# A change to a kernel

A Trainium2 kernel in raw Bass. Each change is traced through the code before it is run; then its result is given, and at the end why.

## The inputs

From the reference program:

~~~python
D_MODEL = 1024
BATCH = 1
SEQ = 512
DEPTH = 2
HEAD_DIM = 64
N_EVEN = (DEPTH + 1) // 2
N_ODD = DEPTH // 2
NORM_EPS = 1e-6
D_FF = ((8 * D_MODEL // 3 + 255) // 256) * 256
POOL_WINDOWS = (2, 4, 8, 16)
POOL_GROUPS = len(POOL_WINDOWS)
POOL_WIDTH = D_MODEL // 4
POOL_GC = POOL_WIDTH // POOL_GROUPS
ATTN_Q_HEADS = (3 * D_MODEL // 4) // HEAD_DIM
ATTN_KV_HEADS = ATTN_Q_HEADS // 3
GQA_GROUP = ATTN_Q_HEADS // ATTN_KV_HEADS
WINDOW = 128
ATTN_BLOCK = 128
ROPE_THETA = 10000.0
EVEN_IN = POOL_WIDTH + (ATTN_Q_HEADS + 2 * ATTN_KV_HEADS) * HEAD_DIM
EVEN_MIX = POOL_WIDTH + ATTN_Q_HEADS * HEAD_DIM
CONV_CH = D_MODEL // 2
CONV_K = 31
SSM_INNER = D_MODEL
SSM_HEAD_DIM = 64
SSM_HEADS = SSM_INNER // SSM_HEAD_DIM
SSM_GROUPS = 4
SSM_STATE = 128
SSM_CONV = 4
SSM_CHUNK = 128
SSM_XBC = SSM_INNER + 2 * SSM_GROUPS * SSM_STATE
ODD_IN = 2 * CONV_CH + SSM_INNER + SSM_XBC + 2 * SSM_HEADS
ODD_MIX = CONV_CH + SSM_INNER
GRID_W = 64
Q_BLOCK = 128
EPS = 1e-6
def setup_inputs(seed=0):
    out = dict(first_inputs(seed))
    for name, value in second_inputs(seed + 1).items():
        if name != "x":
            out[name + "_2"] = value
    return out
def setup_inputs(seed=0):
    import zlib
    import numpy as np
    out = dict(_drawn_inputs(seed))
    spreads = {}
    factors = {'ev_sink': 8.0,
     'cv_ln_b': 4.383,
     'ssm_conv_b': 2.782,
     'q_norm_g_2': 7.412,
     'k_norm_g_2': 7.501,
     'q_a_norm_g_2': 5.779}
    for name, (base, spread) in spreads.items():
        noise = np.random.default_rng([zlib.crc32(name.encode()), seed]).standard_normal(out[name].shape)
        drawn = base * np.exp(spread * noise) if base else spread * noise
        out[name] = jnp.asarray(drawn.astype(out[name].dtype))
    for name, factor in factors.items():
        out[name] = (out[name] * factor).astype(out[name].dtype)
    return out
~~~

## The kernel

This version passes the check below. Parts that the changes do not touch are left out, as marked.

~~~python
from contextlib import ExitStack
import concourse.bass as bass
import numpy as np
from concourse import mybir
P = 128
S = 512
D = 1024
KD = D // P
F = 2816
NF = F // P
EPS = 1e-6
RING = 6
# ... lines 13 to 15 left out
SUMS_B, SPREAD_B = 1, 3
SHORT = ("even", "odd", "mix2")
PIECES = 4
PIECE = 256
OPEN, WHOLE = 3, 2
FIRST = OPEN + WHOLE
SUM_K, FACTOR_K = 0, 4
DOWN = (8, 8, 6)
ACCS = 5
STAT, SPREAD = 5, 6
TURNED, HEADS = 5, (4, 7)
BEHIND = 3
F2 = 4096
NH = F2 // 2 // P
HD = 64
NEG = -1e30
POOL_W, Q_HEADS, KV_HEADS = 256, 12, 4
EVEN_PAIRS = [(0, 3), (1, 4), (2, 5), (6, 9), (7, 10), (8, 11)]
EVEN_ORDER = [("lin", 0), ("lin", 1), ("lin", 2), ("lin", 3), ("lin", 4), ("rot", 2), ("rot", 3)]
for _i in range(5, 10):
    EVEN_ORDER += [("lin", _i)] + ([("grp", (_i - 7) // 2)] if _i in (7, 9) else []) + [("rot", _i - 1)]
EVEN_ORDER += [("val", 0), ("rot", 9), ("val", 1), ("turn", 0), ("turn", 1)]
CONV_K, CONV_T = 31, 4
# ... lines 39 to 44 stand in the diff
RAWS = 5
QK = 96
ALU = mybir.AluOpType
ACT = mybir.ActivationFunctionType
F32 = mybir.dt.float32
F32R = mybir.dt.float32r
class Counts:
    def __init__(self):
        self.blocks = 0
        self.tiles = 0
        self.hidden = 0
        self.sums = 0
        self.squares = 0
        self.norms = 0
        self.xr = 0
        self.xn = 0
        self.units = 0
        self.heads = 0
        self.rounded = 0
        self.marks = {}
    def at(self, name):
        return self.marks.get(name, 0)
    def copy(self):
# ... lines 68 to 82 left out
    def link(self, ins):
        self.eng.wait_ge(self.sem, self.step(ins))
def build(nc, t, stop=99):
    with ExitStack() as ctx:
# ... lines 87 to 108 left out
        g_lo, = over("work", ("g_lo", [P, CONV_T, S], F32R))
        work = sb("work", [P, KD, S])
        sq = work[:, 6:8, :]
        factor = sqsum[:]
        sig, h = work[:, 0:2, :], work[:, 2:4, :]
        pbuf = work[:].rearrange("p (g a) s -> p g a s", a=2)
        raw = work[:, 2:6, :]
# ... lines 116 to 122 left out
        odd_fixed = [("o_tab", [P, 2 + 2 * P], F32), ("o_small", [P, 234], F32), ("o_a", [32, 2], F32),
                     ("o_r", [32, S], F32), ("o_dt", [P, 4, 32], F32), ("o_nr", [P, 4, 32], F32),
# ... lines 125 to 127 left out
        o_tab, o_small, o_a, o_r, o_dt, o_nr, o_mask, identb, o_r3, o_part, o_pick, o_x, o_b, o_c, o_xt, o_z, o_g, o_cv = over(
            "hh", *odd_fixed, ("o_xt", [P, 4, D], F32), ("o_z", [P, KD, S], F32), ("o_g", [P, CONV_T, S], F32),
            ("o_cv", [P, CONV_T, S], F32))
        y_lo, _, z_hi, g_hi = over("hh", *[(n + "_", s, d) for n, s, d in odd_fixed[:-2]], ("y_lo", [P, 2, SG, S], F32R),
                                   ("gap1", [P, 4, D], F32), ("z_hi", [P, KD, S], F32R), ("g_hi", [P, CONV_T, S], F32R))[-4:]
        o_y = over("hh", *[(n + "__", s, d) for n, s, d in odd_fixed], ("gap1_", [P, 4, D], F32), ("o_y", [P, KD, S], F32))[-1]
        o_at, o_bt, o_ct, o_kt = (work[:, 6, q * P:(q + 1) * P] for q in range(4))
        o_ln = work[:, 7, 0:P]
# ... lines 136 to 139 left out
        b_tab, b_small, c_hi, c_lo, b_qk, b_va, b_rot, _, b_qn, b_qr, b_kn, b_kr, b_vb = over(
            "hh", *tab2, *head2, *mid2, ("b_qn", [P, 4, S], F32), ("b_qr", [P, 2, S], F32), ("b_kn", [P, 4, S], F32),
            ("b_kr", [P, S], F32), ("b_vb", [P, 4, S], F32))
        (ya_hi, ya_lo, b_turned, yb_hi, yb_lo, mm_hi, mm_lo) = over(
            "hh", *[(n + "_", s, d) for n, s, d in tab2], ("ya_hi", [P, 4, S], F32R), ("ya_lo", [P, 4, S], F32R),
# ... lines 145 to 157 left out
        blocks_done, acc_drained = sem("blocks_done"), sem("acc_drained")
# ... lines 159 to 177 left out
        a_ready, glu_done, xbc_done, z_done = sem("a_ready"), sem("glu_done"), sem("xbc_done"), sem("z_done")
# ... lines 179 to 181 left out
        dt_arg, dt_exp, dt_log, steps_ready = sem("dt_arg"), sem("dt_exp"), sem("dt_log"), sem("steps_ready")
# ... lines 183 to 199 left out
        def drained(n):
            return ACCS + n + 1
# ... lines 202 to 224 left out
        def idle_pe(pe, to, n):
            for _ in range(n):
# ... lines 227 to 241 left out
        def spread(pe, c, to=SPREAD):
# ... lines 243 to 302 left out
        def tail_square_act(act, c, e, h, y=None):
            if y is not None:
                act.wait_ge(acc_drained, drained(e.tiles - 2 + h))
# ... lines 306 to 318 left out
        def grow_dve(dve, ch, e, gain, y, added, short, low):
# ... lines 320 to 322 left out
            def scaled(i):
                h, k = divmod(i, KD)
# ... lines 325 to 332 left out
            for i in range(2 * KD):
                h, k = divmod(i, KD)
# ... lines 335 to 339 left out
                if i == (5 if short else 6):
                    post_rstd_dve(dve, e, 1)
                    dve.wait_ge(acc_drained, drained(e.tiles - 1))
# ... lines 343 to 346 left out
        def last_dve(dve, e, gain, y, added):
            tail_copy_dve(dve, e, 0, y, added)
            post_rstd_dve(dve, e, 0)
            def scaled(i):
                h, k = divmod(i, KD)
# ... lines 352 to 358 left out
            for i in range(2 * KD):
                h, k = divmod(i, KD)
# ... lines 361 to 368 left out
                if i == 6:
                    post_rstd_dve(dve, e, 1)
                    dve.wait_ge(acc_drained, drained(e.tiles - 1))
                if i == KD - 1:
                    scaled(i + 1)
        def last_pool(pool, e):
            for i in range(0, 2 * KD, 2):
                h, k = divmod(i, KD)
# ... lines 377 to 380 left out
        def pre_dve(dve, ch, e, gain, prev):
# ... lines 382 to 384 left out
            def low(i):
                h, k = divmod(i, KD)
# ... lines 387 to 396 left out
            for k in range(1, KD):
                ins = dve.tensor_tensor(sqsum[:], work[:, 0, :] if k == 1 else sqsum[:], work[:, k, :], ALU.add)
# ... lines 399 to 404 left out
        def pre_act(act, e, gain, first, y=None, short=False):
# ... lines 406 to 412 left out
            for i in range(2 * KD):
                h, k = divmod(i, KD)
# ... lines 415 to 420 left out
                act.activation(work[:, k, half(h)], x[:, k, half(h)], ACT.Square).then_inc(x_squared, 1)
# ... lines 422 to 433 left out
        def pre_pe(pe, e, first, opened):
# ... lines 435 to 442 left out
            def high(i, tiles):
                h, k = divmod(i, KD)
# ... lines 445 to 448 left out
            def low(i, tiles):
                h, k = divmod(i, KD)
# ... lines 451 to 498 left out
        def squares_pool(pool, ch, src, which, ready, done=None):
# ... lines 500 to 532 left out
        def y_act(act, c, m, y):
            act.wait_ge(sum_used, c.sums + m + 1)
            act.wait_ge(acc_drained, drained(c.tiles + m))
# ... lines 536 to 578 left out
        def ffn_act(act, c, e):
            B, T, H = c.blocks, c.tiles, c.hidden
            for n in range(NF):
                for j in (2 * n, 2 * n + 1):
                    round_ahead(act, B + j)
                act.wait_ge(acc_drained, drained(T + 2 * n))
# ... lines 585 to 590 left out
        def ffn_dve(dve, ch, c):
            B, T, H = c.blocks, c.tiles, c.hidden
            for n in range(NF):
# ... lines 594 to 601 left out
                dve.wait_ge(acc_drained, drained(T + 2 * n + 1))
# ... lines 603 to 614 left out
        def stream_sp(sp, g, arr, n, at=None, then=None):
# ... lines 616 to 752 left out
        def attend_act(act, c, units, turned):
            n = len(units)
            for s in range(n + BEHIND + 2):
# ... lines 756 to 762 left out
                if s < n:
# ... lines 764 to 768 left out
                    if u["nsink"] is not None:
                        act.activation(r[:, 6:8], r[:, 6:8], ACT.Exp)
                    for side in range(2):
                        scale = u["scale"] if u["col"] is None else stat[:, 0, u["col"] + side:u["col"] + side + 1]
                        ins = act.activation(pbuf[:, g % 4, side, 0:u["keys"]], scores[g % 2][:, side, 0:u["keys"]], ACT.Exp,
# ... lines 774 to 809 left out
        e_vt = work[:, 0:2, :]
# ... lines 811 to 827 left out
        def even_pe(pe, c, e):
            k = Counts()
            k.blocks = c.blocks + FIRST
            for n, (kind, i) in list(enumerate(EVEN_ORDER))[FIRST:]:
                tile = c.tiles + n
                out = bank[tile % ACCS][:]
                if kind in ("lin", "val"):
                    project(pe, k, tile, [xs_of(xh, xl, KD)])
                elif kind == "turn":
                    pe.wait_ge(acc_drained, acc_free(tile))
                    pe.wait_ge(acc_drained, drained(c.tiles + EVEN_ORDER.index(("val", i))))
# ... lines 839 to 851 left out
            pe.wait_ge(acc_drained, drained(c.tiles + len(EVEN_ORDER) - 1))
# ... lines 853 to 874 left out
        def even_act(act, c):
            g = c.blocks
            for n, (kind, i) in enumerate(EVEN_ORDER):
                if kind in ("lin", "val"):
# ... lines 879 to 881 left out
                if kind == "lin" and i >= 2:
                    act.wait_ge(blocks_done, block_done(g - 1))
                    act.activation(raw[:, i % 4, :], bank[(c.tiles + n) % ACCS][:], ACT.Copy).then_inc(raw_copied, 1)
                if kind == "grp":
                    act.wait_ge(acc_drained, drained(c.tiles + n))
# ... lines 887 to 891 left out
        def even_dve(dve, ch, c):
# ... lines 893 to 902 left out
            def pools(i):
                dve.wait_ge(acc_drained, drained(c.tiles + 1))
# ... lines 905 to 915 left out
            for n, (kind, i) in enumerate(EVEN_ORDER):
                src = bank[(c.tiles + n) % ACCS][:]
                if kind == "lin" and i < 2:
# ... lines 919 to 924 left out
                elif kind == "lin":
# ... lines 926 to 929 left out
                elif kind == "rot":
# ... lines 931 to 935 left out
                    dve.wait_ge(acc_drained, drained(c.tiles + n))
                    dve.tensor_tensor(e_qk[:, i - 2, :], e_qk[:, i - 2, :], tmp[:, i % 2, :], ALU.add)\
                       .then_inc(rotated, 1)
                elif kind == "grp":
                    side += 1
                    dve.wait_ge(side_done, side)
                    dve.wait_ge(rotated, sum(k == "rot" for k, _ in EVEN_ORDER[:n]))
                    dve.tensor_scalar(tmp[:, i, :], src, e_small[:, i:i + 1], None, ALU.mult).then_inc(acc_drained, 1)
                    dve.wait_ge(pool_rounded, i + 1)
                    dve.tensor_tensor(m_lo[:, i, :], tmp[:, i, :], m_hi[:, i, :].bitcast(F32), ALU.subtract)\
                       .then_inc(pool_split, 1)
                    dve.wait_ge(pool_split, i + 1)
                elif kind == "turn":
                    side += 1
                    dve.wait_ge(side_done, side)
                    dve.tensor_copy(e_v[:, i, :], src).then_inc(acc_drained, 1)
                else:
                    dve.wait_ge(blocks_done, block_done(c.blocks + 10 + i))
                    dve.tensor_tensor(e_vt[:, i, :], src, factor, ALU.mult).then_inc(acc_drained, 1)
                    if i == 0:
                        constants()
            dve.wait_ge(acc_drained, drained(c.tiles + len(EVEN_ORDER) - 1))
            dve.wait_ge(rotated, 8)
            attend_dve(dve, ch, c, even_units(), even_turned)
            k = c.copy()
            k.tiles += len(EVEN_ORDER)
            out_dve(dve, ch, k, 1, c.blocks + 12, y)
        SIGN, BACK, MASK_F, MASK_B = 0, 1, 2, 2 + P
# ... lines 964 to 977 stand in the diff
                sp.wait_ge(blocks_done, block_done(c.blocks - 1))
                sp.dma_start(o_tab[:], t["tab_odd"]).then_inc(odd_loaded, 16)
                sp.dma_start(o_small[:], t["od_small"]).then_inc(odd_loaded, 16)
            stream_sp(sp, c.blocks, t["od_in"], ODD_LINS, RING - 1, tables)
            g = c.blocks + ODD_LINS
            for m in range(KD):
                for b, nk in enumerate((8, 4)):
                    load(sp, g + 2 * m + b, t["od_out"][m][:, b * 1024:b * 1024 + nk * P])
        def odd_pool(pool, c):
            g = c.blocks + ODD_LINS
            loaded = CONV_AT + AHEAD + 1
            stream_pool(pool, c.blocks, loaded)
            pool.wait_ge(g_made, 1)
            ch, series = Chain(pool, conv_tap), Chain(pool, series_step)
            ch.link(conv(pool, 3, TAPS[0], o_cv[:, 3, :]))
            for q, j in enumerate(TAPS[1:]):
                d = j - CONV_K // 2
                a, b = max(0, -d), min(S, S - d)
                pool.wait_ge(conv_product, q + 1)
                ch.link(pool.tensor_tensor(o_cv[:, 3, a:b], o_cv[:, 3, a:b], o_product[:, q % 2, a + d:b + d], ALU.add))
# ... lines 998 to 1015 stand in the diff
            pool.wait_ge(acc_drained, drained(c.tiles + len(ORDER_ODD) - 1))
            for i in range(1, CONV_T):
                pool.wait_ge(conv_copied, min(i + 1, CONV_T - 1))
                if i > 1:
                    pool.wait_ge(conv_added, i - 1)
                pool.tensor_tensor(o_sum, o_cv[:, 0, :] if i == 1 else o_sum, o_cv[:, i, :], ALU.add).then_inc(conv_added, 1)
            stream_pool(pool, g, RING)
            pool.wait_ge(norm_copied, 1)
            for i in range(CONV_T):
                pool.tensor_tensor(o_cv[:, i, :], o_cv[:, i, :], tmp[:, 0, :], ALU.subtract).then_inc(centered, 1)
            squares_pool(pool, ch, o_cv, range(CONV_T), lambda i: (centered, i + 1), conv_squared)
            pool.wait_ge(squares_summed, c.squares + 1)
            squares_pool(pool, ch, o_x, range(4), lambda j: (gated, j + 1))
            pool.wait_ge(norm_copied, 2)
            for i in range(CONV_T):
                pool.tensor_tensor(o_cv[:, i, :], o_cv[:, i, :], tmp[:, 1, :], ALU.mult).then_inc(normed, 1)
            squares_pool(pool, ch, o_x, range(4, KD), lambda j: (gated, j + 1), y_summed)
            stream_pool(pool, g + RING, 2 * KD - RING)
        TAPS = [CONV_K // 2] + [j for j in range(CONV_K) if j != CONV_K // 2]
        def tap_weight(i, j):
            return o_small[:, CW + i * CONV_K + j:CW + i * CONV_K + j + 1]
        def conv(eng, i, j, out):
            d = j - CONV_K // 2
            w = tap_weight(i, j)
            if d == 0:
                return eng.tensor_scalar(out, o_g[:, i, :], w, o_small[:, CB_ + i:CB_ + i + 1], ALU.mult, ALU.add)
            a, b = max(0, -d), min(S, S - d)
            return eng.scalar_tensor_tensor(out=out[:, a:b], in0=o_g[:, i, a + d:b + d], scalar=w,
                                            in1=out[:, a:b], op0=ALU.mult, op1=ALU.add)
        def odd_end(c):
            c.blocks += ODD_LINS + 2 * KD
            c.tiles += len(ORDER_ODD)
# ... lines 1048 to 1058 left out
        def odd_pe(pe, c, e):
            k = c.copy()
            k.blocks += FIRST
            rows = work[0:32, 2, :]
            for at, (kind, n) in enumerate(ORDER_ODD):
                tile = c.tiles + at
                out = bank[tile % ACCS]
                if kind == "lin":
# ... lines 1067 to 1070 left out
                if kind == "turn":
                    half, q = divmod(n, 4)
                    pe.wait_ge(xbc_done, 4 * half + 4)
# ... lines 1074 to 1077 left out
                pe.wait_ge(*{"ta": (dt_arg, 1), "tb": (steps_ready, 1), "tc": (steps_ready, 2)}[kind])
                for q in range(4):
                    tok = slice(q * P, (q + 1) * P)
                    if kind == "tb":
                        mm = pe.matmul(out[0:32, tok], o_dt[:, q, :], ident[:], start=True, stop=True)
                    else:
                        mm = pe.transpose(out[:, q * 32:(q + 1) * 32], rows[:, tok] if kind == "ta" else o_r[:, tok], ident[0:32, 0:32])
                mm.then_inc(side_done, 1)
            T = c.tiles + len(ORDER_ODD)
            cb, outs, decays = scan_banks(T)
            pe.wait_ge(acc_drained, drained(T - 2))
# ... lines 1089 to 1091 left out
            def group(u):
                grp, st = divmod(u, 4)
# ... lines 1094 to 1098 left out
            def scan(p, half):
                head, st = units[2 * p]
                out, wide = bank[outs[head // 2 % 2]], S - st * P
                if half == 0:
# ... lines 1103 to 1105 left out
                    if p == 1:
                        pe.wait_ge(acc_drained, drained(T - 1))
# ... lines 1108 to 1116 left out
            for s in range(n + LAG):
# ... lines 1118 to 1121 left out
                u, late = divmod(s + 1, 4)
# ... lines 1123 to 1135 left out
                if s < n:
# ... lines 1137 to 1144 left out
                    for d, (lo, hi, mask) in enumerate(((st * P, S, o_mask[:, 0, :]), (0, (st + 1) * P, o_mask[:, 1, :]))):
                        row = d * SH + head
# ... lines 1147 to 1152 left out
                if s >= LAG:
                    scan(*divmod(s - LAG, 2))
# ... lines 1155 to 1157 left out
            def y_part(j, m):
                b, at = divmod(CONV_T + j, 8)
# ... lines 1160 to 1182 left out
            pe.wait_ge(w_rest, B + 6)
            for q in range(CONV_T + KD):
                if q >= CONV_T:
                    pe.wait_ge(xl_ready, c.xn + q - CONV_T + 1)
                b, at = divmod(q, 8)
                mm = three(pe, bank[(T + 2) % ACCS][:], (B + 4 + b) % RING, at, hi[q], lo[q], q == 0, q == CONV_T + KD - 1)
            mm.then_inc(blocks_done, 2)
            k.blocks, k.tiles = B + 6, T + 3
            out_pe(pe, k, e, [(hi[0:8], lo[0:8]), (hi[8:], lo[8:])], 3)
        def odd_act(act, c):
            act.wait_ge(odd_loaded, 32)
            act.activation(o_a[:, 0:1], o_small[0:32, ALOG:ALOG + 1], ACT.Exp).then_inc(a_ready, 1)
            B, T = c.blocks, c.tiles
            def product(q):
                if q >= 2:
                    act.wait_ge(conv_tap, q)
                act.activation(o_product[:, q % 2, :], o_g[:, 3, :], ACT.Copy, scale=tap_weight(3, TAPS[q + 1]))\
                   .then_inc(conv_product, 1)
            for at, (kind, n) in enumerate(ORDER_ODD):
                if kind == "turn":
                    half, q = divmod(n, 4)
                    act.wait_ge(turns_done, n + 1)
                    act.activation(o_xt[:, q, half * S:(half + 1) * S], bank[(T + at) % ACCS][:], ACT.Copy).then_inc(x_turned, 1)
# ... lines 1206 to 1213 stand in the diff
                if n:
                    round_ahead(act, B + n)
                if n >= CONV_AT:
                    if n == CONV_AT:
# ... lines 1218 to 1229 stand in the diff
                elif n > 2 * CONV_T + 16:
                    i = n - 2 * CONV_T - 17
                    if i == KD - 1:
# ... lines 1233 to 1242 stand in the diff
            y_k.squares += 1
            y_k.add("std", 1)
            decays = scan_banks(T + len(ORDER_ODD))[2]
            def round_y(j):
                act.wait_ge(gated, j + 1)
                act.activation(z_hi[:, j, :], o_x[:, j, :], ACT.Copy, scale=o_small[:, NG + j:NG + j + 1]).then_inc(y_rounded, 1)
            def gate_g(i):
                act.wait_ge(normed, CONV_T)
                if i >= 2:
                    act.wait_ge(g_split, i - 1)
                act.activation(tmp[:, i % 2, :], o_cv[:, i, :], ACT.Silu, bias=o_small[:, LB + i:LB + i + 1],
                               scale=o_small[:, LG + i:LG + i + 1]).then_inc(g_silu, 1)
                act.wait_ge(g_silu, i + 1)
                act.activation(g_hi[:, i, :], tmp[:, i % 2, :], ACT.Copy).then_inc(g_rounded, 1)
            act.activation(red[:, 0, 11:12], meancol[:, 0:1], ACT.Exp)
            for i in range(CONV_T - 1):
                act.wait_ge(conv_made, i + 1)
                act.activation(o_cv[:, i, :], bank[DWC + i][:], ACT.Copy).then_inc(conv_copied, 1)
            round_ahead(act, B + LAST)
            for s, (head, st) in enumerate(ssm_units()):
                act.wait_ge(decays_spread, s + 1)
                if s >= WEIGHTS:
                    act.wait_ge(scanned, s - WEIGHTS + 1)
                wide = S - st * P
                e = o_e[:, s % WEIGHTS, :]
                act.activation(e[:, 0:wide], bank[decays[s % 2][0]][:, st * P:S], ACT.Exp, bias=o_nr[:, st, head:head + 1])
                act.activation(e[:, wide:640], bank[decays[s % 2][1]][:, 0:(st + 1) * P], ACT.Exp,
                               bias=o_nr[:, st, SH + head:SH + head + 1]).then_inc(exps_ready, 1)
# ... lines 1271 to 1275 left out
            act.wait_ge(acc_drained, drained(T + len(ORDER_ODD) - 1))
# ... lines 1277 to 1287 left out
            k.tiles = T + len(ORDER_ODD)
            out_act(act, k, 2, B + LAST, o_y, 1)
        def odd_dve(dve, ch, c):
            B, T = c.blocks, c.tiles
            dve.wait_ge(odd_loaded, 32)
            ch.link(dve.tensor_copy(o_mask[:, 0, :], o_tab[:, MASK_F:MASK_F + P]))
            ch.link(dve.tensor_copy(o_mask[:, 1, :], o_tab[:, MASK_B:MASK_B + P]))
            ch.link(dve.tensor_copy(identb[:], ident[:]))
            dve.wait_ge(a_ready, 1)
            ch.link(dve.tensor_scalar(o_a[:, 1:2], o_a[:, 0:1], -1.0, None, ALU.mult))
            for q in range(3):
                ch.link(dve.tensor_copy(o_pick[32 * q:32 * (q + 1), :], ident[0:32, 0:32]))
            taps = [(i, j) for j in TAPS for i in (0, 1)] + [(2, j) for j in TAPS]
            last = {}
            def tap():
                if not taps:
                    return
                i, j = taps.pop(0)
                if i in last:
                    dve.wait_ge(dve_step, last[i])
                ins = conv(dve, i, j, bank[DWC + i][:])
                if j == TAPS[-1]:
                    ins.then_inc(conv_made, 1)
                else:
                    last[i] = ch.step(ins)
            A, Bq, C, Dq = (work[0:32, q, :] for q in (2, 3, 4, 5))
            side = c.at("side")
# ... lines 1315 to 1320 stand in the diff
                if kind == "ta":
                    dve.wait_ge(side_done, side + 1)
                    dve.tensor_copy(o_at, src[:, 0:P]).then_inc(acc_drained, 1)
                    dve.wait_ge(acc_drained, drained(T + at))
                    dve.scalar_tensor_tensor(out=o_bt, in0=o_at, scalar=-1.0, in1=o_at, op0=ALU.mult, op1=ALU.min).then_inc(dt_arg, 1)
                    continue
                if kind == "tb":
                    dve.wait_ge(side_done, side + 2)
                    dve.tensor_scalar(Bq, src[0:32, :], o_a[:, 1:2], None, ALU.mult).then_inc(acc_drained, 1)
                    ch.link(dve.memset(Dq, 1.0))
                    dve.wait_ge(acc_drained, drained(T + at))
                    ch.link(dve.tensor_tensor_scan(C, Dq, Bq, 0.0, ALU.mult, ALU.add))
                    ch.link(dve.tensor_scalar(Bq, Bq, o_tab[0:32, BACK:BACK + 1], None, ALU.mult))
                    dve.scalar_tensor_tensor(out=o_r[:], in0=C, scalar=o_tab[0:32, SIGN:SIGN + 1], in1=Bq,
                                             op0=ALU.mult, op1=ALU.add).then_inc(steps_ready, 1)
                    dve.wait_ge(steps_ready, 2)
                    ch.link(dve.tensor_copy(o_r3[0:32, :], o_r[:]))
                    ch.link(dve.tensor_tensor(Bq, o_r[:], o_r3[0:32, :], ALU.subtract))
                    ch.link(dve.tensor_copy(o_part[:], Bq))
                    ch.link(dve.tensor_copy(o_r3[32:64, :], o_part[:]))
                    dve.tensor_tensor(o_r3[64:96, :], Bq, o_part[:], ALU.subtract).then_inc(parts_ready, 1)
                    continue
                if kind == "tc":
# ... lines 1344 to 1356 stand in the diff
                            ch.link(ins)
                        else:
                            ins.then_inc(g_made, 1)
# ... lines 1360 to 1367 stand in the diff
                    o = src
                    def w(j):
                        return o_small[:, SW + i * SSM_K + j:SW + i * SSM_K + j + 1]
                    src = work[:, 2 + i % 2, :]
                    dve.tensor_tensor(src, o[:], factor, ALU.mult).then_inc(xbc_drained, 1)
                    tap()
                    dve.wait_ge(xbc_drained, i + 1)
                    dve.wait_ge(xbc_begun, i + 1)
                    for j, (a, b, d) in ((0, (2, S, -2)), (1, (1, S, -1)), (3, (0, S - 1, 1))):
                        if j:
                            tap()
                            dve.wait_ge(dve_step, at)
                        ins = dve.scalar_tensor_tensor(out=o[:, a:b], in0=src[:, a + d:b + d], scalar=w(j), in1=o[:, a:b],
                                                       op0=ALU.mult, op1=ALU.add)
                        if j < 3:
# ... lines 1383 to 1400 stand in the diff
            while taps:
                tap()
            k = c.copy()
            T2 = T + len(ORDER_ODD)
            cb, outs, _ = scan_banks(T2)
            units = ssm_units()
            n = len(units)
            def gate_y(j):
                if j in (0, KD - 1):
                    dve.wait_ge(z_done, KD - 1 if j == 0 else KD)
                dve.wait_ge(scanned, 16 * (j // 2) + 14 + 2 * (j % 2))
                dve.scalar_tensor_tensor(out=o_x[:, j, :], in0=o_x[:, j, :], scalar=o_small[:, DS + j:DS + j + 1],
                                         in1=bank[outs[j % 2]][:], op0=ALU.mult, op1=ALU.add).then_inc(pair_read, 1)
                dve.wait_ge(pair_read, j + 1)
                dve.tensor_tensor(o_x[:, j, :], o_x[:, j, :], o_z[:, j, :], ALU.mult).then_inc(gated, 1)
            def split_y(j):
                dve.wait_ge(y_rounded, j + 1)
                dve.scalar_tensor_tensor(out=y_lo[:, j % 2, j // 2, :], in0=o_x[:, j, :], scalar=o_small[:, NG + j:NG + j + 1],
                                         in1=z_hi[:, j, :].bitcast(F32), op0=ALU.mult, op1=ALU.subtract).then_inc(y_split, 1)
            for s in range(1, n + LAG + 2, 2):
                if s == 4 * MEAN_K - 1:
                    dve.wait_ge(mean_ready, 1)
                    dve.tensor_copy(tmp[:, 0, :], bank[cb[MEAN_K % 2]][:]).then_inc(norm_copied, 1)
# ... lines 1424 to 1469 left out
        COS_A, SIN_A, COS_B, SIN_B, ROT_A, ROT_B = 0, S, 2 * S, 3 * S, 4 * S, 4 * S + P
# ... lines 1471 to 1477 left out
        ORDER2 += [("upr", 0), ("rot", 3), ("upr", 1), ("turn", 0), ("upn", 0), ("rotup", 0), ("upn", 1), ("rotup", 1)]
# ... lines 1479 to 1538 left out
        def b_sq(q):
            return work[:, 3 + q % 5, :]
        b_vt = work[:, 1, :]
# ... lines 1542 to 1548 left out
        def mix2_pe(pe, c, e):
# ... lines 1550 to 1570 left out
            for kind, i in ORDER2:
# ... lines 1572 to 1581 left out
                elif kind == "turn":
                    pe.wait_ge(acc_drained, acc_free(tile))
                    pe.wait_ge(acc_drained, drained(c.tiles + TILES2.index(("va", 0))))
# ... lines 1585 to 1599 left out
                elif kind in ("rot", "rotkr", "rotup"):
                    src, made = rotated_tile(kind, i)
                    turn = b_rot[:] if kind == "rot" and i < 4 else b_tab[:, ROT_A:ROT_A + P] if kind == "rot" else \
                        b_tab[:, ROT_B:ROT_B + P]
                    pe.wait_ge(acc_drained, acc_free(tile))
                    pe.wait_ge(acc_drained, drained(c.tiles + TILES2.index(made)))
                    pe.wait_ge(tables_loaded, 48 + 32 * (c.at("tables") + 1))
                    pe.matmul(out, turn, src, start=True, stop=True).then_inc(side_done, 1)
                elif kind in ("upr", "upn"):
                    u = UPS2.index((kind, i))
# ... lines 1610 to 1632 left out
            pe.wait_ge(acc_drained, drained(c.tiles + len(TILES2) - 1))
# ... lines 1634 to 1649 left out
            def gate():
# ... lines 1651 to 1654 left out
            attend_pe(pe, k, units, mix2_turned, {len(units) + BEHIND: gate} if late else
                      {len(units) + BEHIND - 1: gate, len(units) + BEHIND: gate}, {2: lambda: values(0), 3: lambda: values(2)})
            for m in range(KD):
                for _ in range(2 if m else 1 if late else 0):
                    gate()
# ... lines 1660 to 1687 left out
        def mix2_act(act, c, layer):
# ... lines 1689 to 1691 left out
            for kind, i in ORDER2:
# ... lines 1693 to 1698 left out
                if (kind, i) in LINS2 or (kind in ("upr", "upn") and UPS2.index((kind, i)) % 2 == 0) or (kind, i) == ("kn", 0):
                    round_ahead(act, g + (1 if g < c.blocks + OPEN else 0))
                    g += 1
                if kind in ("qk", "cq", "kv"):
                    q = NORMS2.index((kind, i))
                    act.wait_ge(acc_drained, drained(T + n))
                    if q >= 5:
                        act.wait_ge(squares_summed, c.squares + max(q - 5 - KR, KV) + 1)
                    dst = b_qk[:, i, :] if kind == "qk" else c_raw[:, i if kind == "cq" else QR + i, :]
                    act.activation(b_sq(q), dst, ACT.Square).then_inc(x_squared, 1)
                elif kind == "spread" and i >= RAWS:
                    for q in range(QR if i == RAWS else KR):
                        j = q if i == RAWS else QR + q
                        if q == (QR if i == RAWS else KR) - 1:
                            act.wait_ge(acc_drained, drained(T + n))
# ... lines 1714 to 1722 left out
            for m in range(KD):
                for q in range(2):
                    round_ahead(act, g)
                    g += 1
                    act.wait_ge(acc_drained, drained(T + 4 * m + q))
                    act.activation(work[:, q, :], work[:, q, :], ACT.Sigmoid,
# ... lines 1729 to 1732 left out
                act.activation(mm_hi[:, m, :], work[:, 2, :], ACT.Copy).then_inc(merged_rounded, 1)
            k.tiles = T + 4 * KD
            out_act(act, k, 1, g, y)
        def mix2_dve(dve, ch, c):
# ... lines 1737 to 1741 left out
            for kind, i in ORDER2:
# ... lines 1743 to 1750 left out
                if kind == "sum":
                    if i in ROOTS2:
                        dve.wait_ge(std_ready, c.at("std") + 1 + list(ROOTS2).index(i))
# ... lines 1754 to 1776 left out
                elif kind == "turn":
# ... lines 1778 to 1800 left out
                elif kind in ("rot", "rotkr", "rotup"):
                    side, rots = side + 1, rots + 1
                    dst, _ = rotated_tile(kind, i)
# ... lines 1804 to 1806 left out
                    dve.tensor_tensor(work[:, 0, :], src[:], b_tab[:, sin:sin + S], ALU.mult).then_inc(acc_drained, 1)
                    if kind == "rot" and i < 4:
                        dve.wait_ge(x_squared, c.at("sq") + NORMS2.index(("qk", i)) + 1)
                        ch.link(dve.scalar_tensor_tensor(out=dst, in0=dst, scalar=b_small[:, 0:1],
                                                         in1=b_tab[:, COS_A:COS_A + S], op0=ALU.mult, op1=ALU.mult))
                    else:
                        ch.link(dve.tensor_tensor(dst, dst, b_tab[:, cos:cos + S], ALU.mult))
                    dve.tensor_tensor(dst, dst, work[:, 0, :], ALU.add).then_inc(rotated, 1)
                elif kind in ("upr", "upn"):
                    u = UPS2.index((kind, i))
# ... lines 1817 to 1836 left out
            for m in range(KD):
                for q in range(2):
                    dve.wait_ge(blocks_done, block_done(g + 3 * m + q))
                    dve.tensor_tensor(work[:, q, :], bank[(T + 4 * m + q) % ACCS][:], factor, ALU.mult).then_inc(acc_drained, 1)
# ... lines 1841 to 1844 left out
                dve.tensor_tensor(work[:, 2, :], work[:, 0, :], bank[(T + 4 * m + 2) % ACCS][:], ALU.mult).then_inc(acc_drained, 1)
                dve.tensor_tensor(work[:, 3, :], work[:, 1, :], bank[(T + 4 * m + 3) % ACCS][:], ALU.mult).then_inc(acc_drained, 1)
                dve.wait_ge(acc_drained, drained(T + 4 * m + 3))
                dve.tensor_tensor(work[:, 2, :], work[:, 2, :], work[:, 3, :], ALU.add).then_inc(merged, 1)
                dve.wait_ge(merged_rounded, G + m + 1)
                dve.tensor_tensor(mm_lo[:, m, :], work[:, 2, :], mm_hi[:, m, :].bitcast(F32), ALU.subtract)\
# ... lines 1851 to 1880 left out
        def ffn2_act(act, c, e):
            B, T, H = c.blocks, c.tiles, c.hidden
            for part in range(2):
                for j in range(NH):
                    round_ahead(act, B + j)
                    act.wait_ge(acc_drained, drained(T + j))
# ... lines 1887 to 1929 left out
        for kind, _ in PHASES:
# ... lines 1931 to 1943 left out
        def _(sp):
# ... lines 1945 to 1959 left out
            for i in range(2 * KD):
                h, k = divmod(i, KD)
# ... lines 1962 to 1965 left out
        def _(pool):
# ... lines 1967 to 1971 left out
            for n, (kind, i) in enumerate(PHASES):
# ... lines 1973 to 1981 left out
                elif n == 0:
# ... lines 1983 to 1985 left out
                    pool.sem_inc(w_rest, 1)
# ... lines 1987 to 1992 left out
        def _(pe):
# ... lines 1994 to 2015 left out
        def _(act):
            c = Counts()
            for i in range(PIECES):
                h, q = divmod(i, PIECES // 2)
# ... lines 2020 to 2044 left out
        def _(dve):
            c = Counts()
            ch = Chain(dve, dve_step)
            dve.sem_inc(acc_drained, ACCS)
            dve.sem_inc(hl_done, 2)
            dve.sem_inc(sum_used, 2)
            for n, width in enumerate((D, CONV_T * P, QR * P, KR * P)):
# ... lines 2052 to 2079 left out
def tiles_of(w):
    K, N = w.shape
    return np.ascontiguousarray(w.reshape(K // P, P, N // P, P).transpose(2, 1, 0, 3).reshape(N // P, P, K))
def columns(v):
    return v.reshape(-1, P).T
def even_table():
    f = np.float32
# ... lines 2087 to 2089 left out
    mask = np.concatenate([np.where(j >= q, 0, NEG), np.zeros((P, P)), np.where(j <= q, 0, NEG)], 1)
    s = np.arange(S)
    inv_count = np.stack([1.0 / (np.clip(s + w - w // 2, 0, S) - np.clip(s - w // 2, 0, S)) for w in (2, 4, 8, 16)])
    pool = np.concatenate([np.repeat(inv_count[0:2], HD, 0), np.repeat(inv_count[2:4], HD, 0)], 1)
    return np.concatenate([np.cos(ang), np.sin(ang), mask, pool, rotation(P, HD)], 1).astype(f)
def rotation(n, width, first=0):
    r = np.zeros((n, n), np.float32)
# ... lines 2097 to 2100 left out
def second_table():
    f = np.float32
    row, col = np.repeat(np.arange(S // 64), 64).astype(f), np.tile(np.arange(64), S // 64).astype(f)
    def angles(dim):
# ... lines 2105 to 2107 left out
        return np.concatenate([r, r, c, c], 1).T.astype(f)
    a, b = np.tile(angles(HD), (2, 1)), angles(32)
    b = np.tile(b, (4, 1))
    return np.concatenate([np.cos(a), np.sin(a), np.cos(b), np.sin(b), rotation(P, 32), rotation(P, 16)], 1).astype(f)
def lay_out(a):
    r = {}
    r["x"] = np.ascontiguousarray(a["x"][0].T.reshape(KD, P, S).transpose(1, 0, 2))
    gate, up, down = a["ffn_w_gate"], a["ffn_w_up"], a["ffn_w_down"]
    r["ffn_up"] = np.stack([np.stack([tiles_of(gate[l, i]), tiles_of(up[l, i])], 1).reshape(2 * NF, P, D)
                            for l in range(2) for i in range(2)])
    r["ffn_down"] = np.stack([tiles_of(down[l, i]) for l in range(2) for i in range(2)])
    g = [a["norm_w"].reshape(12, D)] + [a[n][l:l + 1] for l in range(2)
                                        for n in ("pre_mix_g_2", "post_mix_g_2", "pre_ffn_g_2", "post_ffn_g_2")]
    r["gains"] = np.ascontiguousarray(np.concatenate(g).reshape(20, KD, P).transpose(2, 0, 1))
    w = a["ev_w_in"][0]
    qw, kw = Q_HEADS * HD, KV_HEADS * HD
    q0, k0, v0 = POOL_W, POOL_W + qw, POOL_W + qw + kw
    q_cols = np.concatenate([np.arange(HD) + HD * head for pair in EVEN_PAIRS for head in pair])
    r["ev_in"] = tiles_of(np.concatenate([w[:, :q0], w[:, k0:v0], w[:, q0 + q_cols], w[:, v0:]], 1))
    w = a["ev_w_out"][0]
    r["ev_out"] = tiles_of(np.concatenate([w[:POOL_W], w[POOL_W + q_cols]]))
    wg = np.zeros((P, 2, P), np.float32)
    for g in range(4):
        half = slice(g % 2 * HD, g % 2 * HD + HD)
        wg[half, g // 2, half] = a["ev_pool_w"][0, g]
    r["ev_wg"] = wg
    r["ev_small"] = np.ascontiguousarray(np.concatenate(
        [columns(a["ev_pool_scale"][0]), np.broadcast_to(a["ev_sink"][0][np.array(EVEN_PAIRS).reshape(-1)], (P, Q_HEADS))], 1))
    r["tab_even"] = even_table()
    w = a["od_w_in"][0]
# ... lines 2138 to 2145 stand in the diff
    steps[:2 * SH, 1] = a["ssm_A_log"][0].reshape(-1)
    r["od_small"] = np.ascontiguousarray(np.concatenate([
        a["cv_dw_w"][0].reshape(CONV_K, CONV_T, P).transpose(2, 1, 0).reshape(P, -1), columns(a["cv_dw_b"][0]),
        columns(a["cv_ln_g"][0]), columns(a["cv_ln_b"][0]),
        a["ssm_conv_w"][0].reshape(SSM_K, 16, P).transpose(2, 1, 0).reshape(P, -1), columns(a["ssm_conv_b"][0]),
        columns(np.repeat(a["ssm_D"][0], HD)), columns(a["ssm_norm_w"][0]), steps], 1))
    s, l = np.arange(P)[:, None], np.arange(P)[None]
    back = (np.arange(P) >= SH)[:, None]
    r["tab_odd"] = np.concatenate([np.where(back, -1, 1), back, np.where(l >= s, 0, NEG), np.where(l <= s, 0, NEG)],
                                  1).astype(np.float32)
    a_cols = np.concatenate([np.arange(HD) + HD * head for j in range(4) for head in (j, j + 4)])
    ins, ups, kvs, gates, outs, smalls, fup, fdown = ([] for _ in range(8))
    for i in range(2):
        w = a["w_in_2"][i]
        kr = np.tile(w[:, 1408:1440], (1, 4))
        ins.append(tiles_of(np.concatenate([w[:, 768:1408], w[:, 512:640], w[:, a_cols], kr, w[:, 640:768]], 1)))
        up = a["w_q_up_2"][i].reshape(QR * P, 8, QK)
        nope, rope = np.split(tiles_of(np.concatenate([up[:, :, :HD].reshape(QR * P, -1), up[:, :, HD:].reshape(QR * P, -1)], 1)), [4])
        ups.append(np.concatenate([rope, nope]).transpose(1, 0, 2).reshape(P, -1))
        kv = a["w_kv_up_2"][i].reshape(KR * P, 8, 2, HD)
        kn, vb = (np.ascontiguousarray(kv[:, :, j]).reshape(KR * P, 8 * HD) for j in range(2))
        kvs.append(np.stack([tiles_of(kn).transpose(1, 0, 2).reshape(P, -1), vb.reshape(KR, P, 8 * HD).transpose(1, 0, 2).reshape(P, -1)]))
        ga, gb = tiles_of(w[:, 1440:1440 + D]), tiles_of(w[:, 1440 + D:])
        br = np.concatenate([tiles_of(a["w_branch_a_2"][i][a_cols]), tiles_of(a["w_branch_b_2"][i])], 2)
        gates.append(np.stack([ga, gb, br], 1).reshape(3 * KD, P, D))
        outs.append(tiles_of(a["w_o_2"][i]))
        smalls.append(np.concatenate([np.tile(a["q_norm_g_2"][i], 2)[:, None], np.tile(a["k_norm_g_2"][i], 2)[:, None],
                                      columns(a["q_a_norm_g_2"][i]), columns(a["kv_a_norm_g_2"][i]),
                                      np.zeros((P, 1), np.float32), columns(a["b_gate_2"][i])], 1))
        fup.append(tiles_of(a["w_ffn_up_2"][i]).reshape(2, NH, P, D))
        fdown.append(np.stack([tiles_of(part).reshape(KD, P, 2, D).transpose(0, 2, 1, 3).reshape(2 * KD, P, D)
# ... lines 2177 to 2182 left out
def kernel(**inputs):
# ... lines 2184 to 2191 left out
    return np.ascontiguousarray(got.results[0]["out_x"].transpose(1, 0, 2).reshape(D, S).T)[None]
~~~

## The check

Each version is built for the chip and then run in the instruction-level simulator with its race detector on. The run must end, and the outputs must be finite and agree with the reference within bounds. A version can fail by a data race, a semaphore race, a deadlock, NaN or inf, wrong values, a read of memory that it has not written, or a refusal by the build. The simulator fills memory that was never written with NaN and refuses most reads of bytes that still belong to an earlier tile.

## Change 1, to the kernel above

~~~diff
--- before.py
+++ after.py
@@ -39,6 +39,7 @@
 SSM_K = 4
 SH, SG, SN = 16, 4, 128
 ODD_LINS = 2 * CONV_T + 16 + 1 + 8
+STEPS_AT = 6
 LOG_TERMS = 7
 WEIGHTS, LAG = 10, 6
 QR, KR = 3, 2
@@ -964,14 +965,18 @@
         CW, CB_, LG, LB, SW, SB, DS, NG, DTB, ALOG = 0, 124, 128, 132, 136, 200, 216, 224, 232, 233
         LAST = 2 * CONV_T + 25
         MEAN_K, VAR_AT, SPREAD_K = 3, 36, 11
-        ORDER_ODD = [("lin", n) for n in range(2 * CONV_T + 17)]
+        GLUS = [n for n in range(2 * CONV_T + 1) if n != STEPS_AT]
+        XBCS = range(2 * CONV_T + 1, 2 * CONV_T + 17)
+        ORDER_ODD = []
+        for _n in range(2 * CONV_T + 17):
+            ORDER_ODD += [("lin", _n)] + ([("ta", 0)] if _n == STEPS_AT + 1 else [])
         for _q in range(8):
-            ORDER_ODD += [("turn", _q), ("lin", 2 * CONV_T + 17 + _q)] + ([("ta", 0)] if _q == 0 else [])
-            if _q in (4, 6):
-                ORDER_ODD += [("tb" if _q == 4 else "tc", 0)]
+            ORDER_ODD += [("turn", _q), ("lin", 2 * CONV_T + 17 + _q)]
+            if _q in (1, 3):
+                ORDER_ODD += [("tb" if _q == 1 else "tc", 0)]
         CONV_AT = 2 * CONV_T + 1
         TWICE = LAST - 6
-        SERIES_AT = 2 * CONV_T + 19 - CONV_AT + 2
+        SERIES_AT = 2
         DWC = 5
         def odd_sp(sp, c):
             def tables():
@@ -998,18 +1003,21 @@
                 if loaded < ODD_LINS:
                     rest_block(pool, c.blocks + loaded)
                     loaded += 1
+                r = LOG_TERMS - (q - SERIES_AT)
                 if q == SERIES_AT:
                     pool.wait_ge(dt_inverted, 1)
                     series.link(pool.tensor_tensor(o_bt, o_bt, o_ct, ALU.mult))
                     series.link(pool.tensor_tensor(o_ct, o_bt, o_bt, ALU.mult))
                     series.link(pool.tensor_scalar(o_kt, o_ct, 1.0 / (2 * LOG_TERMS + 1), None, ALU.mult))
-                    for r in range(LOG_TERMS - 1, 0, -1):
-                        series.link(pool.tensor_scalar(o_kt, o_kt, 1.0 / (2 * r + 1), None, ALU.add))
-                        series.link(pool.tensor_tensor(o_kt, o_kt, o_ct, ALU.mult))
+                elif 1 <= r < LOG_TERMS:
+                    series.link(pool.tensor_scalar(o_kt, o_kt, 1.0 / (2 * r + 1), None, ALU.add))
+                    series.link(pool.tensor_tensor(o_kt, o_kt, o_ct, ALU.mult))
+                elif r == 0:
                     series.link(pool.tensor_scalar(o_kt, o_kt, 1.0, 2.0, ALU.add, ALU.mult))
                     series.link(pool.tensor_tensor(o_kt, o_kt, o_bt, ALU.mult))
+                elif r == -1:
+                    steps = o_dt[:].rearrange("p a b -> p (a b)")
                     series.link(pool.tensor_scalar(o_at, o_at, 0.0, None, ALU.max))
-                    steps = o_dt[:].rearrange("p a b -> p (a b)")
                     series.link(pool.tensor_tensor(steps, o_kt, o_at, ALU.add))
                     pool.tensor_scalar(o_at, steps, 1e-38, None, ALU.max).then_inc(steps_ready, 1)
             stream_pool(pool, c.blocks + loaded, ODD_LINS - loaded)
@@ -1206,8 +1214,8 @@
                 if kind != "lin":
                     continue
                 tile = bank[(T + at) % ACCS][:]
-                i = n - 2 * CONV_T
-                if 0 <= i < 16:
+                i = n - XBCS[0]
+                if n in XBCS:
                     act.wait_ge(xbc_drained, i + 1)
                     act.activation(tile, work[:, 2 + i % 2, :], ACT.Identity, bias=o_small[:, SB + i:SB + i + 1],
                                    scale=o_small[:, SW + i * SSM_K + 2:SW + i * SSM_K + 3]).then_inc(xbc_begun, 1)
@@ -1218,12 +1226,14 @@
                         act.wait_ge(g_made, 1)
                     for q in range(2 if n >= TWICE else 1):
                         product(n - CONV_AT + max(0, n - TWICE) + q)
-                if n < 2 * CONV_T and n % 2 == 1:
-                    i = n // 2
-                    act.wait_ge(acc_drained, drained(T + n))
+                if n in GLUS and GLUS.index(n) % 2 == 1:
+                    i = GLUS.index(n) // 2
+                    act.wait_ge(acc_drained, drained(T + at))
                     act.activation(work[:, i % 2, :], work[:, i % 2, :], ACT.Sigmoid).then_inc(glu_done, 1)
-                elif 2 * CONV_T <= n < 2 * CONV_T + 16:
-                    i = n - 2 * CONV_T
+                elif n in XBCS:
+                    if n == XBCS[0]:
+                        act.wait_ge(dt_arg, 2)
+                        act.activation(o_bt, o_bt, ACT.Exp).then_inc(dt_exp, 1)
                     dst = (o_x[:, i, :] if i < 8 else o_b[:, i - 8, :] if i < 12 else o_c[:, i - 12, :])
                     act.wait_ge(xbc_convolved, i + 1)
                     act.activation(dst, tile, ACT.Silu).then_inc(xbc_done, 1)
@@ -1233,10 +1243,7 @@
                         continue
                     act.wait_ge(acc_drained, drained(T + at))
                     act.activation(o_z[:, i, :], o_z[:, i, :], ACT.Silu).then_inc(z_done, 1)
-                    if i == 1:
-                        act.wait_ge(dt_arg, 2)
-                        act.activation(o_bt, o_bt, ACT.Exp).then_inc(dt_exp, 1)
-                    elif i == 4:
+                    if i == 0:
                         act.wait_ge(steps_ready, 1)
                         act.activation(o_ln, o_at, ACT.Ln).then_inc(dt_log, 1)
             k, y_k = c.copy(), c.copy()
@@ -1315,6 +1322,10 @@
             for at, (kind, n) in enumerate(ORDER_ODD):
                 src = bank[(T + at) % ACCS]
                 if kind == "turn":
+                    if n == 0:
+                        for i in (15, 16):
+                            dve.wait_ge(xbc_done, i)
+                            dve.sem_inc(acc_drained, 1)
                     dve.wait_ge(x_turned, n + 1)
                     dve.sem_inc(acc_drained, 1)
                     continue
@@ -1344,13 +1355,14 @@
                     dve.wait_ge(side_done, side + 3)
                     dve.wait_ge(dt_log, 1)
                     dve.tensor_tensor(o_nr[:].rearrange("p a b -> p (a b)"), o_ln, src[:, 0:P], ALU.subtract).then_inc(acc_drained, 1)
+                    dve.wait_ge(acc_drained, drained(T + at))
                     continue
                 dve.wait_ge(blocks_done, block_done(B + n))
-                if n < 2 * CONV_T:
-                    i = n // 2
-                    dst = work[:, i % 2, :] if n % 2 else o_g[:, i, :]
+                if n in GLUS:
+                    i, gate = divmod(GLUS.index(n), 2)
+                    dst = work[:, i % 2, :] if gate else o_g[:, i, :]
                     dve.tensor_tensor(dst, src[:], factor, ALU.mult).then_inc(acc_drained, 1)
-                    if n % 2:
+                    if gate:
                         dve.wait_ge(glu_done, i + 1)
                         ins = dve.tensor_tensor(o_g[:, i, :], o_g[:, i, :], work[:, i % 2, :], ALU.mult)
                         if i < CONV_T - 1:
@@ -1360,8 +1372,8 @@
                     for _ in range(3 if n >= 4 else 0):
                         tap()
                     continue
-                if n < 2 * CONV_T + 16:
-                    i = n - 2 * CONV_T
+                if n in XBCS:
+                    i = n - XBCS[0]
                     if i >= 2:
                         dve.wait_ge(xbc_done, i - 1)
                         dve.sem_inc(acc_drained, 1)
@@ -1383,18 +1395,16 @@
                             at = ch.step(ins)
                         else:
                             ins.then_inc(xbc_convolved, 1)
-                elif n == 2 * CONV_T + 16:
-                    dve.wait_ge(xbc_done, 16)
-                    dve.sem_inc(acc_drained, 2)
+                elif n == STEPS_AT:
                     dve.tensor_tensor(A, src[0:32, :], factor[0:32, :], ALU.mult).then_inc(acc_drained, 1)
                     dve.wait_ge(acc_drained, drained(T + at))
                     dve.tensor_scalar(A, A, o_small[0:32, DTB:DTB + 1], None, ALU.add).then_inc(dt_arg, 1)
                 else:
                     i = n - 2 * CONV_T - 17
                     dve.tensor_tensor(o_z[:, i, :], src[:], factor, ALU.mult).then_inc(acc_drained, 1)
-                    for _ in range((6, 6, 5, 6, 2, 5, 7, 8)[i]):
+                    for _ in range((6, 2, 6, 6, 6, 6, 6, 7)[i]):
                         tap()
-                if n == 2 * CONV_T + 19:
+                if n == XBCS[1]:
                     dve.wait_ge(dt_exp, 1)
                     ch.link(dve.tensor_scalar(o_ct, o_bt, 2.0, None, ALU.add))
                     dve.reciprocal(o_ct, o_ct).then_inc(dt_inverted, 1)
@@ -2138,8 +2148,8 @@
     cc = CONV_T * P
     pairs = np.concatenate([np.arange(P) + P * i + cc * j for i in range(CONV_T) for j in range(2)])
     z0, x0, d0 = 2 * cc, 2 * cc + D, 2 * cc + D + D + 2 * SG * SN
-    r["od_in"] = tiles_of(np.concatenate([w[:, pairs], w[:, x0:d0], w[:, d0:], np.zeros((D, P - 2 * SH), np.float32),
-                                          w[:, z0:x0]], 1))
+    r["od_in"] = tiles_of(np.concatenate([w[:, pairs[:STEPS_AT * P]], w[:, d0:], np.zeros((D, P - 2 * SH), np.float32),
+                                          w[:, pairs[STEPS_AT * P:]], w[:, x0:d0], w[:, z0:x0]], 1))
     r["od_out"] = tiles_of(a["od_w_out"][0])
     steps = np.zeros((P, 2), np.float32)
     steps[:2 * SH, 0] = a["ssm_dt_bias"][0].reshape(-1)
~~~

### Trace

1. The hunks in order.
- `STEPS_AT = 6` is a new module constant.
- `GLUS`, `XBCS` and `ORDER_ODD` are rebuilt. The steps projection moves to n=6, "ta" follows lin 7, and "tb"/"tc" follow z lins 26 and 28. `SERIES_AT` becomes 2.
- Pool: the series over `o_at/o_bt/o_ct/o_kt` (work row 6) is spread over q=2..10.
- ACT: xbc and GLU indices are renumbered; the `dt_exp` Exp moves to n=9 and the Ln to z0.
- DVE: turn 0 gives two `acc_drained` increments; "tc" gains a wait; GLU, xbc and steps are renumbered; z tap counts change; the reciprocal moves to n=10.
- Host: the `od_in` columns are reordered.

2. Numbering. `CONV_T`=4 gives `GLUS`=[0,1,2,3,4,5,7,8], `XBCS`=9..24, z=25..32. Tile positions: lin 0..7 at 0..7, ta 8, lin 8 at 9, lin 9..24 at 10..25, turn0 26, z0 27, turn1 28, z1 29, tb 30, turn2 31, z2 32, turn3 33, z3 34, tc 35, turn4 36, up to turn7 42 and z7 43. The total is 33+8+3=44, as before, and the last two entries are still turn 7 and lin 32, so `drained(T - 2)` and `drained(T - 1)` keep their meaning.

3. Do host blocks match? `pairs[:768]` is six blocks (GLU pairs 0..2), then 32 steps columns padded to 128, then two blocks (pair 3), 16 xbc and 8 z: 33 blocks. Block 6 is steps. `divmod(GLUS.index(n), 2)` gives n=7 → (3,0) and n=8 → (3,1). This agrees.

4. `acc_drained` must equal tiles in order. DVE adds one each for lin 0..7, ta, and lin 8: ten, so ACT's `drained(T + at)` at n=8 (at=9) is met exactly by that tile. At ta, `drained(T + 8)` needs nine above the base, which it has. The xbc tiles lag two: i=2 adds for tile 10, and i=15 adds for tile 23. Turn 0 then adds tiles 24 and 25 after `xbc_done` 15 and 16, followed by its own. PE tile 29 needs tile 24; tile 28 needs tile 23, added at xbc 15. ACT reaches xbc_done 16 before its turn 0, with no dependence on DVE's turn. No cycle.

5. Can a sequencer `sem_inc` overtake an operation's increment and meet someone else's wait? Turn k+1 after z_k: DVE waits `x_turned`, and ACT issues that turn only after `act.wait_ge(acc_drained, drained(T + at))` for z_k. Hence z_k's increment has landed, even for z6, where fewer taps remain. The case without such cover is tc followed by turn 4, since ACT skips tc. The added `dve.wait_ge(acc_drained, drained(T + at))` covers it. tb has its own wait. At turn 0 no own increment is pending: the last operation increment was lin 8, whose `glu_done` wait follows its landing.

6. Steps memory. A is `work[0:32, 2, :]`, written at n=6 while GLU uses work rows 0 and 1. The in-place bias add waits `drained(T+6)`: seven tiles counted. PE's ta waits `dt_arg` 1 and reads A. DVE overwrites row 2 at n=9, after ta's `side_done` wait. Does the VectorE read-after-write need a semaphore? The Trainium skill says the drain does not make a same-engine read safe; each step here has a wait: `o_at` → `drained(T+8)`, and A → `drained(T+6)`.

7. `o_at`/`o_bt` now appear in row 6 at n=7. The squares in rows 0..7 feed `sqsum`, and factor, used from n=0, comes after that sum, so those reads are earlier. The xbc phase touches rows 2 and 3. `o_product` is defined in lines left out; it ran beside the series in the old order also: products span n=9..32, old series after n=24. An overlap would have existed there already.

8. Exp and reciprocal. DVE ta raises `dt_arg` to 2 before lin 8. ACT at n=9 first does the Identity (`xbc_drained` 1), round_ahead, the `g_made` wait and product 0, then Exp in place, then waits `xbc_convolved` 1. DVE n=9 needs `xbc_begun` 1, already given. DVE n=10 needs `xbc_begun` 2, which ACT gives after n=9, then `dt_exp` 1, already past. The xbc branch has no `continue`, so the final `if n == XBCS[1]` is reached. The shadowed `at` and `src` are not used there. No cycle.

9. `g_made` moves from n=7 to n=8. ACT first needs it at n=9 and Pool before q=0. DVE's mult there waits `glu_done` 4; ACT's Sigmoid waits tile 9, which follows n=7's write to `o_g[:, 3, :]`. Ordered. Taps at n=4,5,7,8 read only channels 0 and 1, finished at n=1 and n=3.

10. Pool series by hand: q=0, r=9; q=1, r=8: no branch taken. q=2, r=7: wait, multiply, square, seed 1/15. q=3..8: r=6..1, the same six Horner pairs. q=9: r=0, times `o_bt`. q=10: r=-1, steps and `steps_ready`. Arithmetic order is unchanged and every operation is linked. `o_bt` is overwritten only after `dt_inverted`, which follows DVE's read and ACT's Exp.

11. Does Pool's early wait at q=2 starve anything? The add for q=2 is issued before the wait; ACT's product 4 needs `conv_tap` 4, which is that add. `dt_inverted` comes at DVE n=10, needing block 10. Before q=0 Pool has streamed `CONV_AT + AHEAD + 1` blocks, numbers 0..9+AHEAD, and q=0..2 add three more, while ACT at n=10 has already given product 1. `round_ahead` and `rest_block` bodies are left out; the printed dependencies do not close a loop. `steps_ready` 1 at q=10 needs product 10, ACT n=19, before ACT waits at n=25.

12. tb at position 30: PE waits `steps_ready` 1. DVE uses rows 3, 4 and 5 of work after turn 0's `xbc_done` 16, so row 3's last xbc reads are over. DVE's `steps_ready` 2 follows Pool's 1 through `side_done`. tc waits `dt_log`, given by ACT at z0 from Pool's `o_at`; `o_nr` is written and its increment awaited. PE's scan waits `drained(T - 2)`, so ACT's later reads of `o_nr` follow.

13. Taps: 93 in all. GLU takes 12 and xbc 48, leaving 33; z calls 6+2+6+6+6+6=32 and z6 takes the last. Extra calls return at once; `conv_made` is reached before the scan. DWC banks 5..7 stay apart from accumulator banks 0..4.

14. Operands: Pool touches only SBUF; the DVE operations keep one PSUM tensor input; no new tensor is allocated. The riskiest access is the `acc_drained` bookkeeping around tc and turn 4, closed by the added wait; next is A's early write in row 2, closed by `dve.wait_ge(side_done, side + 1)`. No fault remains on the printed lines; residual doubt lies in the omitted ring helpers and `o_product`. The forecast is a pass.

Verdict before the run: it passes the check (chance of passing: 85 in 100).

### Result

The version passed the check. It also gave the right result on a Trainium2 chip.

## Why change 1 passed

A near version failed with a semaphore race:

~~~text
SemaphoreRace: PE (I-12442) waits for semaphore $116 acc_drained >= 233, which can be met by DVE (I-29875) (incremented it to 233) and also by DVE (I-29875) (incremented it to 233), DVE (I-29877) (incremented it to 234), DVE (I-29879) (incremented it to 235): on hardware the wait may pass after either.
~~~

From that version to this one:

~~~diff
--- before.py
+++ after.py
@@ -1356,4 +1356,5 @@
                     dve.wait_ge(dt_log, 1)
                     dve.tensor_tensor(o_nr[:].rearrange("p a b -> p (a b)"), o_ln, src[:, 0:P], ALU.subtract).then_inc(acc_drained, 1)
+                    dve.wait_ge(acc_drained, drained(T + at))
                     continue
                 dve.wait_ge(blocks_done, block_done(B + n))
~~~

The easiest break is the `acc_drained` count once "tc" stands before turn 4. "tc" raises the count when its `dve.tensor_tensor(o_nr[:]...` completes; turn 4 raises it with `dve.sem_inc(acc_drained, 1)`, preceded only by `dve.wait_ge(x_turned, n + 1)`. The ACT loop issues turn 4 without waiting for "tc". The Trainium skill's PSUM page says a sequencer increment can fire while an earlier engine instruction is still in flight, so turn 4's could count in place of "tc"'s.

The added `dve.wait_ge(acc_drained, drained(T + at))` holds DVE until "tc" has landed. The near version lacks only that line, and its message names PE waiting for 233, met by I-29875 alone or together with I-29877 and I-29879. Likely these are "tc", turn 4 and z4, since one wait stands before each of the latter two. The PE wait is likely for tile 40, turn 6, which reuses the bank of tile 35, "tc", five tiles earlier. Different increments can meet that wait, as the message says, and this is an error because turn 4's increment is ordered neither after the wait nor after "tc"'s increment, which the wait counted.

The kernel before the change has no such wait. There "tc" was tile 41 of 44, and no tile of the phase's own loop lay five places later; that this protected it is likely.

The trace in hindsight. Step 5 decided it: "The case without such cover is tc followed by turn 4, since ACT skips tc", closed with the added wait. The near version's message bears out both halves. Step 10's "every operation is linked" leaves out the last one, which raises `steps_ready` instead.

Step 11 left `round_ahead` and `rest_block` unread, and step 7 did not see where `o_product` lies; the pass settles both for the simulator, and the right result on the chip supports it there. Recounted: 44 tiles, "tc" at 35; 93 taps = 12 + 48 + 32 + 1; series stages q=2 to q=10. Step 14 ranks the same place as riskiest.

To carry over. When tiles are reordered and one semaphore counts both completed operations and bare `sem_inc` calls, check for each operation that something waits for its increment before the next bare one. Do this most of all where a later tile now waits for that exact count.
